# A change to a kernel

A Trainium2 kernel in Tile. Each change is traced through the code before it is run; then its result is given, and at the end why.

## The inputs

From the reference program:

~~~python
D_MODEL = 2048
BATCH = 1
SEQ = 256
DEPTH = 1
GDN_HEADS = 8
GDN_HEAD_DIM = 128
GDN_WIDTH = GDN_HEADS * GDN_HEAD_DIM
GDN_CONV = 4
GDN_CHUNK = 64
MOBA_HEADS = 8
MOBA_HEAD_DIM = 128
MOBA_WIDTH = MOBA_HEADS * MOBA_HEAD_DIM
MOBA_BLOCK = 256
MOBA_TOPK = 3
MOBA_QBLOCK = 64
ROPE_THETA = 500000.0
ROPE_DIM = MOBA_HEAD_DIM // 4
D_FF = 5632
FFN_CONV = 3
NORM_EPS = 1e-6
NEG_INF = -1e30
IN_SPLITS = (3 * GDN_WIDTH, GDN_HEADS, GDN_HEADS, GDN_WIDTH, 3 * MOBA_WIDTH, D_MODEL, D_MODEL)
IN_DIM = sum(IN_SPLITS)
MIX_WIDTH = D_MODEL
POOL_WIDTH = MIX_WIDTH // 2
RWKV_WIDTH = MIX_WIDTH - POOL_WIDTH
POOL_WINDOWS = (2, 4, 8, 16)
N_POOL_GROUPS = len(POOL_WINDOWS)
POOL_GROUP = POOL_WIDTH // N_POOL_GROUPS
HEAD_SIZE = 64
N_RWKV_HEADS = RWKV_WIDTH // HEAD_SIZE
D_DECAY_LORA = 64
D_AAA_LORA = 64
D_MV_LORA = 32
D_GATE_LORA = 160
D_FF_2 = 4 * D_MODEL
D_PLE = 256
GN_EPS = 64e-5
SHIFT_WIDTH = 3 * RWKV_WIDTH + D_DECAY_LORA + D_AAA_LORA + D_GATE_LORA
def setup_inputs(seed=0):
    out = dict(first_inputs(seed))
    for name, value in second_inputs(seed + 1).items():
        if name != "x":
            out[name + "_2"] = value
    return out
def setup_inputs(seed=0):
    import zlib
    import numpy as np
    out = dict(_drawn_inputs(seed))
    spreads = {}
    factors = {'ln1': 3.78,
     'gdn_norm': 6.972,
     'ln2': 3.351,
     'ffn_conv_bias': 6.657,
     'attn_norm_2': 3.914,
     'k_k_2': 59.2,
     'k_a_2': 3.153,
     'gn_g_2': 60.472,
     'gn_b_2': 63.992,
     'mlp_norm_2': 12.21,
     'ple_norm_2': 200.0,
     'final_norm_2': 21.348,
     'pool_scale_2': 3.318,
     'p_2': 8.0,
     'w_ple_gate_2': 8.0,
     'w_ple_proj_2': 8.0}
    for name, (base, spread) in spreads.items():
        noise = np.random.default_rng([zlib.crc32(name.encode()), seed]).standard_normal(out[name].shape)
        drawn = base * np.exp(spread * noise) if base else spread * noise
        out[name] = jnp.asarray(drawn.astype(out[name].dtype))
    for name, factor in factors.items():
        out[name] = (out[name] * factor).astype(out[name].dtype)
    return out
~~~

## The kernel

This version passes the check below. Parts that the changes do not touch are left out, as marked.

~~~python
import math
from contextlib import ExitStack
import numpy as np
import concourse.bass as bass
import concourse.tile as tile
from concourse import mybir
from concourse._compat import with_exitstack
F32 = mybir.dt.float32
F32R = mybir.dt.float32r
I32 = mybir.dt.int32
AF = mybir.ActivationFunctionType
ALU = mybir.AluOpType
AX = mybir.AxisListType
T = 256
D = 2048
KT = 16
KC = 2
NEG = -1e30
WINDOWS = (2, 4, 8, 16)
def _const_tables():
    p = np.arange(128)[:, None]
    f = np.arange(128)[None, :]
    t0, t1, t2 = [], [], []
    def add(tables, name, a):
        for t in tables:
            t.append((name, np.broadcast_to(a, (128, a.shape[1])).astype(np.float32)))
# ... lines 27 to 37 left out
    add([t1], "freq", np.tile(inv, 8)[:, None])
    add([t1], "sgn", np.tile(np.repeat([-1.0, 1.0], 16), 4)[:, None])
# ... lines 40 to 51 left out
        out.append((np.ascontiguousarray(np.concatenate([a for _, a in tab], axis=1)), cols))
    return out
CONSTS = _const_tables()
_t0 = float(np.float32(np.round(2 * math.pi * 2 ** 6) / 2 ** 6))
_t1 = float(np.round((2 * math.pi - _t0) * 2 ** 20) / 2 ** 20)
TWO_PI = (_t0, _t1, float(np.float32(2 * math.pi - _t0 - _t1)))
PI_LO = 3.1415925
PARAMS = [
# ... lines 60 to 64 left out
PROW, NROW = {}, []
for _i, _ps in enumerate(PARAMS):
    _o = 0
    for _n, _r in _ps:
        PROW[_n] = (_i, _o)
        _o += _r
    NROW.append(_o)
NPT = [-(-r // 128) for r in NROW]
def lockstep(gens):
    gens = list(gens)
    while gens:
        gens = [g for g in gens if next(g, gens) is not gens]
def flat(ap):
    names = " ".join(f"a{i}" for i in range(len(ap.shape)))
    return ap.rearrange(f"{names} -> ({names})")
@with_exitstack
def two_blocks_kernel(ctx: ExitStack, tc: tile.TileContext, I: dict, out: bass.AP, dbg=None):
    nc = tc.nc
    dbg = dbg or {}
    cpool = ctx.enter_context(tc.tile_pool(name="cpool", bufs=1))
    wraw = ctx.enter_context(tc.tile_pool(name="wraw", bufs=3))
    whi = ctx.enter_context(tc.tile_pool(name="whi", bufs=3))
    wlo = ctx.enter_context(tc.tile_pool(name="wlo", bufs=3))
    tmp = ctx.enter_context(tc.tile_pool(name="tmp", bufs=2))
    dram = ctx.enter_context(tc.tile_pool(name="dram", bufs=1, space=bass.MemoryType.DRAM))
    phase = ExitStack()
    quad = phase.enter_context(tc.tile_pool(name="quad", bufs=1))
    pp = ctx.enter_context(tc.tile_pool(name="pp", bufs=2, space=bass.MemoryType.PSUM))
    ps = ctx.enter_context(tc.tile_pool(name="ps", bufs=4, space=bass.MemoryType.PSUM))
    act, mm = nc.scalar.activation, nc.tensor.matmul
    tt, stt, ts = nc.vector.tensor_tensor, nc.vector.scalar_tensor_tensor, nc.vector.tensor_scalar
    tabs = {}
    def load_consts(i, pool, queue):
        a, cols = CONSTS[i]
        t = pool.tile([128, a.shape[1]], F32, tag=f"C{i}", name=f"C{i}", bufs=1)
        queue.dma_start(t, I[f"consts{i}"])
        for name, (o, w) in cols.items():
            tabs[name] = t[:, o:o + w]
    PT = [(quad, cpool)[i].tile([128, NPT[i] * 128], F32, tag=f"PT{i}", name=f"PT{i}") for i in range(2)]
    x = cpool.tile([128, KT, T], F32, tag="x", name="x")
    def c(name, lo=0, hi=128):
        return tabs[name][lo:hi]
    load_consts(0, cpool, nc.sync)
    ident, one = c("ident"), c("one")
    def prm(name, i, lo=0, hi=128, n=1):
        t, o = PROW[name]
        return PT[t][lo:hi, o + i:o + i + n]
    cnt = [0]
    def nm(s):
        cnt[0] += 1
        return f"{s}_{cnt[0]}"
    def Q(i, dt=F32, shape=(128, 4, T), name="q"):
        return quad.tile(list(shape), dt, tag=f"Q{i}", name=nm(name))
    def tm(tag, F, dt=F32, bufs=2, p=128, pool=None):
        shape = [p] + (list(F) if isinstance(F, (tuple, list)) else [F])
        return (pool or tmp).tile(shape, dt, tag=tag, name=nm(tag), bufs=bufs)
    def wk(tag, F, dt=F32, bufs=2, p=128):
        return tm(tag, F, dt, bufs, p, quad)
    def psum(F=512, p=128):
        shape = [p] + (list(F) if isinstance(F, (tuple, list)) else [F])
        return ps.tile(shape, F32, tag="ps", name=nm("ps"))
    def dump(name, ap):
        if name in dbg:
            nc.sync.dma_start(dbg[name], ap)
    xtok = [[Q(4 * i + q, shape=(128, 512), name="xtok") for q in range(4)] for i in range(2)]
    stq = [Q(8 + i, shape=(128, NPT[i], 128), name="stage") for i in range(2)]
    def load_param(name, rows, queue):
        t, o = PROW[name]
        src = flat(I[name])
        full = src.shape[0] // 128
        r = 0
        while r < full:
            g = o + r
            n = min(full - r, 128 - g % 128)
            queue.dma_start(stq[t][g % 128:g % 128 + n, g // 128],
                            src[r * 128:(r + n) * 128].rearrange("(a b) -> a b", b=128))
            r += n
        rem = src.shape[0] - full * 128
        if rem:
            g = o + full
            queue.dma_start(stq[t][g % 128:g % 128 + 1, g // 128, :rem], src[full * 128:].rearrange("(a b) -> a b", a=1))
    def place_params(t, i, n):
        pt = psum()
        nc.tensor.transpose(pt[:, :n], stq[t][:n, i], ident[:n, :n])
        act(PT[t][:, i * 128:i * 128 + n], pt[:, :n], AF.Copy)
    def other_params():
        t, o = PROW["mu_shift_2"]
        nc.gpsimd.memset(stq[1][:, (o + 26) // 128], 0.0)
        for ps_ in PARAMS:
            for name, rows in ps_:
                if name != "gdn_conv":
                    load_param(name, rows, nc.sync)
        for t in range(2):
            for i in range(NPT[t]):
                place_params(t, i, min(128, NROW[t] - 128 * i))
    ln_rows = tm("nacc", (2, T), bufs=1)[:16, 0, :128]
    nc.scalar.dma_start(ln_rows, I["ln1"].rearrange("o (a b) -> (o a) b", b=128))
    for q in range(4):
        for i in range(2):
            nc.sync.dma_start(xtok[i][q], I["x"][0, i * 128:(i + 1) * 128, q * 512:(q + 1) * 512])
    load_consts(1, quad, nc.scalar)
    load_param("gdn_conv", 96, nc.scalar)
    def rsqrt(dst, src, t):
        ts(out=t.bitcast(I32), in0=src.bitcast(I32), scalar1=1, scalar2=None, op0=ALU.logical_shift_right)
        ts(out=dst.bitcast(I32), in0=t.bitcast(I32), scalar1=-1, scalar2=0x5F3759DF, op0=ALU.mult, op1=ALU.add)
        for f in (3.0, 12.0, 768.0):
            tt(out=t, in0=dst, in1=dst, op=ALU.mult)
            tt(out=t, in0=t, in1=src, op=ALU.mult)
            stt(dst, t, -f, dst, ALU.add, ALU.mult)
        ts(out=dst, in0=dst, scalar1=-1.0 / 8192, scalar2=None, op0=ALU.mult)
    def tiny(shape):
        return tm("tiny", shape, bufs=8)
    def spread(col):
        p2 = psum()
        for i in range(2):
            mm(p2[:, i * 128:(i + 1) * 128], col[:, i:i + 1].to_broadcast([128, 128]), ident, start=(i == 0), stop=True,
               skip_group_check=True)
        rb = tm("rstd", T)
        act(rb, p2[:, :T], AF.Copy)
        return rb
    class Norm:
        def __init__(self, w, w2=None):
            self.w, self.w2 = w, w2
            self.h = cpool.tile([128, KT, T], F32R, tag="xh", name=nm("xh"))
            self.l = cpool.tile([128, KT, T], F32R, tag="xl", name=nm("xl"))
            self.acc = tm("nacc", (2, T), bufs=1)
        def square(self, j, k, add, **kw):
            if k == 0:
                act(self.acc[:, j], x[:, k], AF.Square, **kw)
            else:
                sq = tm("nsq", T, bufs=2)
                act(sq, x[:, k], AF.Square, **kw)
                add(out=self.acc[:, j], in0=self.acc[:, j], in1=sq, op=ALU.add)
        def split(self, k):
            s, w = x[:, k], self.w(k)
            act(self.h[:, k], s, AF.Identity, scale=w)
            stt(self.l[:, k], s, w, self.h[:, k].bitcast(F32), ALU.mult, ALU.subtract)
        def squares(self, k):
            self.square(0, k, nc.gpsimd.tensor_tensor)
            if self.w2 is not None:
                self.square(1, k, tt, scale=self.w2(k))
        def tile(self, k):
            self.split(k)
            self.squares(k)
        def mean(self, j):
            p = psum()
            for i in range(2):
                mm(p[:, i:i + 1], self.acc[:, j, i * 128:(i + 1) * 128], one, start=(i == 0), stop=True,
                   skip_group_check=True)
            m = tiny(2)
            ts(out=m, in0=p[:, :2], scalar1=1.0 / D, scalar2=None, op0=ALU.mult)
            return m
        def finish(self):
            m, r = self.mean(0), tiny(2)
            ts(out=m, in0=m, scalar1=1e-6, scalar2=None, op0=ALU.add)
            rsqrt(r, m, tiny(2))
            return r
        def ops(self):
            return [(self.h[:, k], self.l[:, k]) for k in range(KT)]
    def load_w(W, k0, nk, c0, ncol):
        r = wraw.tile([128, nk, ncol], F32, tag="raw", name=nm("raw"))
        nc.sync.dma_start(r, W[k0 * 128:(k0 + nk) * 128, c0:c0 + ncol].rearrange("(t p) c -> p t c", p=128))
        h = whi.tile([128, nk, ncol], F32R, tag="hi", name=nm("hi"))
        act(h, r, AF.Copy)
        l = wlo.tile([128, nk, ncol], F32R, tag="lo", name=nm("lo"))
        tt(out=l, in0=r, in1=h.bitcast(F32), op=ALU.subtract)
        return h, l
    def group(W, k0, ops, c0, widths, evac):
        nk = len(ops)
        P = pp.tile([128, 4, T], F32, tag="pp", name=nm("pp"))
        ncol = sum(widths)
        kn = max(KC, min(16, 1024 // ncol // 2 * 2))
        for kc in range(0, nk, kn):
            n = min(kn, nk - kc)
            h, l = load_w(W, k0 + kc, n, c0, ncol)
            for j in range(n):
                k = kc + j
                xh, xl = ops[k]
                o = 0
                for m, w in enumerate(widths):
                    first = k == 0 and (m % 2 == 0 or widths[m - 1] < w)
                    last = k == nk - 1
                    mm(P[:w, m], h[:, j, o:o + w], xh, start=first, stop=False, skip_group_check=True)
                    mm(P[:w, m], h[:, j, o:o + w], xl, start=False, stop=False, skip_group_check=True)
                    mm(P[:w, m], l[:, j, o:o + w], xh, start=False, stop=last, skip_group_check=True)
                    o += w
        for m, w in enumerate(widths):
            evac(m, P[:w, m])
    F4 = (128,) * 4
    def split(hi, lo, src):
        act(hi, src, AF.Copy)
        tt(out=lo, in0=src, in1=hi.bitcast(F32), op=ALU.subtract)
    pt = psum()
    nc.tensor.transpose(pt[:, :16], ln_rows, ident[:16, :16])
    ln1 = tm("fa", KT, bufs=1)
    nc.vector.tensor_copy(ln1, pt[:, :16])
    n1 = Norm(lambda k: ln1[:, k:k + 1])
    for k in range(KT):
        if k % 2 == 0:
            p = psum((2, T))
        for i in range(2):
            nc.tensor.transpose(p[:, k % 2, i * 128:(i + 1) * 128], xtok[i][k // 4][:, k % 4 * 128:k % 4 * 128 + 128], ident)
        if k % 2 == 1:
            nc.vector.tensor_copy(x[:, k - 1:k + 1], p)
            n1.split(k - 1)
            n1.split(k)
    for k in range(KT):
        n1.squares(k)
    r1 = spread(n1.finish())
    place_params(0, 0, 96)
    w_in = I["w_in"][0]
    xs = n1.ops()
    def conv_silu(dst, p, f):
        pad = tm("pad", T + 16)
        nc.gpsimd.memset(pad[:, :3], 0.0)
        tt(out=pad[:, 3:T + 3], in0=p, in1=r1, op=ALU.mult)
        a = tm("cva", T, bufs=3)
        act(a, pad[:, 3:T + 3], AF.Identity, scale=prm("gdn_conv", 72 + f))
        for j in range(3):
            stt(a, pad[:, j:j + T], prm("gdn_conv", 24 * j + f), a, ALU.mult, ALU.add)
        act(dst, a.rearrange("p (a b) -> p a b", a=2), AF.Silu)
    LO, HI = slice(0, 64), slice(64, 128)
    kq, vv = {}, {}
    def gdn_proj(half):
        kq[half] = [Q(3 * half + j, shape=(128, 2, 2, 2, 128), name="gdkq") for j in range(2)]
        vv[half] = Q(3 * half + 2, name="gdv")
        for j, part in enumerate("qkv"):
            f0 = 8 * j + 4 * half
            def ev(m, p):
                if part == "v":
                    dst = vv[half][:, m].rearrange("p (a b) -> p a b", a=2)
                else:
                    dst = kq[half][m // 2][:, m % 2, :, 1 - j]
                conv_silu(dst, p, f0 + m)
            group(w_in, 0, xs, f0 * 128, F4, ev)
    zs = {}
    def z_proj(half):
        dst = Q(6 + half, name="zs")
        zs[half] = dst
        def ev(m, p):
            t = tm("cva", T, bufs=3)
            tt(out=t, in0=p, in1=r1, op=ALU.mult)
            act(dst[:, m], t, AF.Silu)
        group(w_in, 0, xs, 3088 + half * 512, F4, ev)
    oah = [Q(8 + i, F32R, name="oah") for i in range(2)]
    oal = [Q(10 + i, F32R, name="oal") for i in range(2)]
    G = wk("G", (8, 2, 8), bufs=1)
    beta, gc, eg, kds, nbe, g, t0, t1 = (G[:, i] for i in range(8))
    def gdn_gates():
        ab = tm("cva", T, bufs=3)[:16]
        group(w_in, 0, xs, 3072, (16,), lambda m, p: tt(out=ab, in0=p, in1=r1[:16], op=ALU.mult))
        hp = tm("hp", (2, 8), bufs=1)
        nc.gpsimd.dma_start(hp[:, 0], I["gdn_a_log"][0:1, :].to_broadcast([128, 8]))
        nc.gpsimd.dma_start(hp[:, 1], I["gdn_dt_bias"][0:1, :].to_broadcast([128, 8]))
        abt = tm("abt", (2, 16), bufs=1)
        p = psum()
        for i in range(2):
            nc.tensor.transpose(p[:, i * 16:(i + 1) * 16], ab[:, i * 128:(i + 1) * 128], ident[:16, :16])
        nc.vector.tensor_copy(abt, p[:, :32].rearrange("p (a b) -> p a b", a=2))
        act(t0, abt[:, :, 0:8], AF.Exp, scale=-1.0)
        ts(out=t0, in0=t0, scalar1=1.0, scalar2=None, op0=ALU.add)
        nc.vector.reciprocal(beta, t0)
        y = tm("y8", (2, 8), bufs=1)
        tt(out=y, in0=abt[:, :, 8:16], in1=hp[:, 1:2].to_broadcast([128, 2, 8]), op=ALU.add)
        ts(out=t0, in0=y, scalar1=0.0, scalar2=None, op0=ALU.max)
        stt(t1, t0, -2.0, y, ALU.mult, ALU.add)
        act(t1, t1, AF.Exp)
        sa = tm("sa8", (2, 8), bufs=1)
        s2 = tm("s28", (2, 8), bufs=1)
        ts(out=s2, in0=t1, scalar1=2.0, scalar2=None, op0=ALU.add)
        nc.vector.reciprocal(s2, s2)
        tt(out=sa, in0=t1, in1=s2, op=ALU.mult)
        tt(out=s2, in0=sa, in1=sa, op=ALU.mult)
        ts(out=t1, in0=s2, scalar1=2.0 / 17, scalar2=2.0 / 15, op0=ALU.mult, op1=ALU.add)
        for d in (13, 11, 9, 7, 5, 3, 1):
            tt(out=t1, in0=t1, in1=s2, op=ALU.mult)
            ts(out=t1, in0=t1, scalar1=2.0 / d, scalar2=None, op0=ALU.add)
        tt(out=t1, in0=t1, in1=sa, op=ALU.mult)
        tt(out=t0, in0=t0, in1=t1, op=ALU.add)
        ea = tm("ea8", 8, bufs=1)
        act(ea, hp[:, 0], AF.Exp)
        for i in range(2):
            stt(g[:, i], t0[:, i], -1.0, ea, ALU.mult, ALU.mult)
        p = psum()
        mm(p[:, 0:16], c("upper"), g, start=True, stop=True)
        mm(p[:, 16:32], c("ones"), g, start=False, stop=True, skip_group_check=True)
        nc.vector.tensor_copy(gc, p[:, 0:16].rearrange("p (a b) -> p a b", a=2))
        act(eg, gc, AF.Exp)
        tt(out=kds, in0=p[:, 16:32].rearrange("p (a b) -> p a b", a=2), in1=gc, op=ALU.subtract)
        act(kds, kds, AF.Exp)
        stt(nbe, beta, -1.0, eg, ALU.mult, ALU.mult)
    def gdn_scales(half):
        p = psum()
        for m in range(4):
            sq = wk("E", (2, 2, 128), bufs=1)
            act(sq, kq[half][m // 2][:, m % 2], AF.Square)
            for i in range(2):
# ... lines 362 to 366 left out
        ts(out=n, in0=p[:, :16].rearrange("p (a b c) -> p a b c", a=2, b=2), scalar1=1e-6, scalar2=None, op0=ALU.add)
        F = tm("gsc", (6, 2, 4))
        rsqrt(F[:, 0:2], n, tiny((2, 2, 4)))
        rk, rq, bk, kdr, nber, egq = (F[:, i] for i in range(6))
        ts(out=rq, in0=rq, scalar1=128 ** -0.5, scalar2=None, op0=ALU.mult)
        tt(out=bk, in0=beta[:, :, hs], in1=rk, op=ALU.mult)
        tt(out=kdr, in0=kds[:, :, hs], in1=rk, op=ALU.mult)
        tt(out=nber, in0=nbe[:, :, hs], in1=rk, op=ALU.mult)
        tt(out=egq, in0=eg[:, :, hs], in1=rq, op=ALU.mult)
# ... lines 376 to 392 left out
        tt(out=mg, in0=ga.unsqueeze(2).to_broadcast([128, 2, 2, 128]), in1=pb, op=ALU.mult)
# ... lines 394 to 399 left out
        pt = psum((4, 128))
# ... lines 401 to 409 left out
    def gdn_post(h, scales, pre):
        half, m = divmod(h, 4)
        rk, rq, bk, kdr, nber, egq = scales
        KQ = kq[half][m // 2][:, m % 2]
# ... lines 414 to 424 left out
        ot = wk("e", (2, 128))
# ... lines 426 to 439 left out
        tt(out=ot[:, 1], in0=pv[:, 1], in1=qs, op=ALU.add)
# ... lines 441 to 445 left out
        ts(out=so, in0=so, scalar1=1.0 / 128, scalar2=1e-6, op0=ALU.mult, op1=ALU.add)
# ... lines 447 to 451 left out
        pt = psum()
# ... lines 453 to 459 left out
    def gdn_half(half):
        sc = gdn_scales(half)
        pre = [gdn_pre(4 * half + m, sc) for m in range(4)]
        Z = inverse16([p[0][:, 0] for p in pre], 2)
        lockstep(gdn_inverse(pre[m:m + 2], Z[:, m:m + 2]) for m in (0, 2))
        for m in (0, 2):
            lockstep(gdn_post(4 * half + m + i, sc, pre[m + i]) for i in range(2))
    def inverse16(At, n):
# ... lines 468 to 470 left out
        s1 = dram.tile([nh * n, 8 * step], F32, tag="s1", name=nm("s1"), bufs=2)
        s2 = dram.tile([2, npart, 256], F32, tag="s2", name=nm("s2"), bufs=2)
        U, Y = (wk(t, T)[:npart].rearrange("p (a b) -> p a b", a=16) for t in ("Ei", "Ei"))
# ... lines 474 to 478 left out
        for t in range(1, 16):
            w = wk("ivp", (16, 16))[:npart, :t, :t]
            tt(out=w, in0=Y[:, :t, :t], in1=U[:, :t, t:t + 1].rearrange("p a b -> p b a").to_broadcast([npart, t, t]),
               op=ALU.mult)
            nc.vector.tensor_reduce(Y[:, :t, t], w, axis=AX.X, op=ALU.add, negate=True)
        nc.sync.dma_start(s2[1], Y.rearrange("p a b -> p (a b)"))
        nc.gpsimd.tensor_copy(U, Y.rearrange("p a b -> p b a"))
        nc.sync.dma_start(s2[0], U.rearrange("p a b -> p (a b)"))
        Z = wk("Z", (nh, n, 2, 16), bufs=1)
        for j in range(2):
            s = s2[j]
            nc.sync.dma_start(Z[:, :, :, j].rearrange("p a b c -> p (a b) c"), bass.AP(tensor=s.tensor, offset=s.offset,
                                                     ap=[[16, 128], [2048, nh * n], [1, 16]]))
        return Z
    def inverse64(At, Z, tag, first=()):
        n = len(At)
        X = wk(tag, (n, 2, 64))
        nc.gpsimd.tensor_tensor(out=X.rearrange("p n j (b t) -> p (n j) b t", t=16),
                                in0=Z.rearrange("p n j t -> p (n j) t").unsqueeze(2).to_broadcast([128, 2 * n, 4, 16]),
                                in1=c("bm16").rearrange("p (b t) -> p b t", t=16).unsqueeze(1)
                                .to_broadcast([128, 2 * n, 4, 16]), op=ALU.mult)
        yield
        for w in (16, 32):
# ... lines 502 to 505 left out
            P = wk("ivp", (n, 64))
            tt(out=P, in0=pq, in1=c(f"lv{w}").unsqueeze(1).to_broadcast([128, n, 64]), op=ALU.mult)
            yield
            pd = psum((n, 2, 64))
            for i in range(n):
                for s in (LO, HI):
                    mm(pd[s, i, 1], P[s, i], X[s, i, 1], start=(i == 0), stop=True, skip_group_check=True)
                    if w == 16 or s in first:
                        mm(pd[s, i, 0], X[s, i, 1], P[s, i], start=False, stop=True, skip_group_check=True)
            if w == 32:
                return X, pd
            tt(out=X, in0=X, in1=pd, op=ALU.subtract)
            yield
    def gdn_inverse(pre, Z):
        At = [p[0][:, 0, i] for p in pre for i in range(2)]
        X, pd = yield from inverse64(At, Z.rearrange("p h n j t -> p (h n) j t"), "X", (LO,))
        tt(out=X[LO, :, 0], in0=X[LO, :, 0], in1=pd[LO, :, 0], op=ALU.subtract)
        for s in (LO, HI):
            for h in range(2):
                o = slice(2 * h, 2 * h + 2)
                tt(out=pre[h][0][s, 0, :, s], in0=X[s, o, 1], in1=pd[s, o, 1], op=ALU.subtract)
        yield
        pq = psum((4, 64))
        for i in range(4):
            mm(pq[HI, i], At[i][LO, HI], X[LO, i, 0], start=(i == 0), stop=True, skip_group_check=True)
        P = wk("ivp", (4, 64))
        act(P[HI], pq[HI], AF.Copy)
        yield
        pd = psum((4, 64))
        for i in range(4):
            mm(pd[LO, i], P[HI, i], At[i][HI, HI], start=(i == 0), stop=True, skip_group_check=True)
        for h in range(2):
            act(pre[h][0][LO, 0, :, HI], pd[LO, 2 * h:2 * h + 2], AF.Copy, scale=-1.0)
        yield
    rope = tm("nacc", (2, T), bufs=1)[:32]
    posi = tm("nsq", T, dt=I32, bufs=2)[:32]
    nc.gpsimd.dma_start(posi, I["positions"][0:1, :].to_broadcast([32, T]))
    ang = tm("cva", T, bufs=3)[:32]
    nc.vector.tensor_copy(ang, posi)
    ts(out=ang, in0=ang, scalar1=c("freq", 0, 32), scalar2=None, op0=ALU.mult)
    for j, shift in ((0, 0.25), (1, 0.0)):
        n = tm("cva", T, bufs=3)[:32]
        ts(out=n, in0=ang, scalar1=1.0 / (2 * math.pi), scalar2=shift, op0=ALU.mult, op1=ALU.add)
        ts(out=n, in0=n, scalar1=12582912.0, scalar2=None, op0=ALU.add)
        ts(out=n, in0=n, scalar1=12582912.0, scalar2=None, op0=ALU.subtract)
        r = rope[:, j]
        stt(r, n, -TWO_PI[0], ang, ALU.mult, ALU.add)
        for part in TWO_PI[1:]:
            stt(r, n, -part, r, ALU.mult, ALU.add)
        if j == 0:
            ts(out=r, in0=r, scalar1=math.pi / 2, scalar2=None, op0=ALU.add)
        ts(out=r, in0=r, scalar1=PI_LO, scalar2=-PI_LO, op0=ALU.min, op1=ALU.max)
        act(r, r, AF.Sin)
    ts(out=rope[:, 1], in0=rope[:, 1], scalar1=c("sgn", 0, 32), scalar2=None, op0=ALU.mult)
    def rotate(d):
        sh = tm("cva", T, bufs=3)[:32]
        nc.vector.stream_shuffle(sh, d, [(i + 16) % 32 for i in range(32)])
        nc.gpsimd.tensor_tensor(out=d, in0=d, in1=rope[:, 0], op=ALU.mult)
        nc.gpsimd.tensor_tensor(out=sh, in0=sh, in1=rope[:, 1], op=ALU.mult)
        nc.gpsimd.tensor_tensor(out=d, in0=d, in1=sh, op=ALU.add)
    qb = {}
    def attn_proj(half):
        qb[half] = [Q((12, 0)[half] + j, name="qb") for j in range(3)]
        for j in range(3):
            dst = qb[half][j]
            def ev(m, p):
                tt(out=dst[:, m], in0=p, in1=r1, op=ALU.mult)
                if j < 2:
                    rotate(dst[:32, m])
            group(w_in, 0, xs, 4112 + 1024 * j + 512 * half, F4, ev)
    obh, obl = {}, {}
    def attn_head(h):
# ... lines 578 to 585 left out
        s = wk("A", (4, 128))
        tt(out=s[:, 0:4:2], in0=p[:, 0:4:2], in1=c("amask").unsqueeze(1).to_broadcast([128, 2, 128]), op=ALU.add)
        act(s[:, 1], p[:, 1], AF.Copy)
        mx, sm = tiny(2), tiny(2)
        rng = ((0, 0, 1), (1, 1, 3))
        for i, a, b in rng:
            nc.vector.tensor_reduce(mx[:, i:i + 1], s[:, a:b], axis=AX.XY, op=ALU.max)
        ts(out=mx, in0=mx, scalar1=-(128 ** -0.5), scalar2=None, op0=ALU.mult)
        for i, a, b in rng:
            act(s[:, a:b], s[:, a:b], AF.Exp, scale=128 ** -0.5, bias=mx[:, i:i + 1], accum_out=sm[:, i:i + 1])
        nc.vector.reciprocal(sm, sm)
        for i, a, b in rng:
            ts(out=s[:, a:b], in0=s[:, a:b], scalar1=sm[:, i:i + 1], scalar2=None, op0=ALU.mult)
        pt, pv = psum((4, 128)), psum((4, 128))
        for j in range(3):
            nc.tensor.transpose(pt[:, j], s[:, j], ident)
        for i in range(2):
            nc.tensor.transpose(pv[:, i], v[:, i * 128:(i + 1) * 128], ident)
        pT, vT = wk("X", (3, 128)), wk("ivp", (2, 128))
        nc.vector.tensor_copy(pT, pt[:, :3])
        act(vT, pv[:, :2], AF.Copy)
        po = psum()
        mm(po[:, :128], vT[:, 0], pT[:, 0], start=True, stop=True)
        mm(po[:, 128:T], vT[:, 0], pT[:, 1], start=False, stop=False, skip_group_check=True)
        mm(po[:, 128:T], vT[:, 1], pT[:, 2], start=False, stop=True, skip_group_check=True)
        split(obh[half][:, m], obl[half][:, m], po[:, :T])
    gdn_proj(0)
    gdn_gates()
    other_params()
    z_proj(0)
    gdn_half(0)
    gdn_proj(1)
    z_proj(1)
    gdn_half(1)
    attn_proj(0)
    for h in range(4):
        attn_head(h)
    attn_proj(1)
    for h in range(4, 8):
        attn_head(h)
    sg = {}
    def gate(col, j):
        dst = sg[j] = Q(7, name="sg")
        def ev(m, p):
            t = tm("cva", T, bufs=3)
            tt(out=t, in0=p, in1=r1, op=ALU.mult)
            act(dst[:, m], t, AF.Sigmoid)
        group(w_in, 0, xs, col + 512 * j, F4, ev)
    def pairs(hs, ls):
        return [(h[:, m], l[:, m]) for h, l in zip(hs, ls) for m in range(4)]
    mg, mh, ml = {}, {}, {}
    oab = pairs(oah, oal)
    for j in range(4):
        gate(7184, j)
        mg[j] = Q((12, 13, 14, 15)[j], name="mg")
        group(I["w_branch_a"][0], 0, oab, 512 * j, F4,
              lambda m, p: tt(out=mg[j][:, m], in0=p, in1=sg[j][:, m], op=ALU.mult))
    obb = pairs([obh[i] for i in range(2)], [obl[i] for i in range(2)])
    for j in range(4):
        gate(9232, j)
        mh[j] = Q((8, 9, 10, 11)[j], F32R, name="mh")
        def ev(m, p):
            if m == 0:
                ml[j] = Q((0, 1, 2, 3)[j], F32R, name="ml")
            t = tm("cva", T, bufs=3)
            tt(out=t, in0=p, in1=sg[j][:, m], op=ALU.mult)
            tt(out=t, in0=t, in1=mg[j][:, m], op=ALU.add)
            split(mh[j][:, m], ml[j][:, m], t)
        group(I["w_branch_b"][0], 0, obb, 512 * j, F4, ev)
    def residual(W, k0, ops, norm=None, each=None):
        for j in range(4):
            def ev(m, p):
                k = 4 * j + m
                tt(out=x[:, k], in0=x[:, k], in1=p, op=ALU.add)
                if norm is not None:
                    norm.tile(k)
            group(W, k0, ops, 512 * j, F4, ev)
    n2 = Norm(lambda k: prm("ln2", k))
    residual(I["w_out"][0], 0, pairs([mh[j] for j in range(4)], [ml[j] for j in range(4)]), n2)
    r2 = spread(n2.finish())
    for k in range(KT):
        dump(f"x1_{k}", x[:, k])
    RING = ((4, 5), (6, 7), (12, 13), (14, 15), (8, 9), (10, 11), (0, 1))
    w_up, w_down = I["w_up"][0], I["w_down"][0]
    hid = {}
    xs = n2.ops()
    def conv3(p, f):
        pad = tm("pad", T + 16)
        nc.gpsimd.memset(pad[:, :2], 0.0)
        tt(out=pad[:, 2:T + 2], in0=p, in1=r2, op=ALU.mult)
        a = tm("cva", T, bufs=3)
        act(a, pad[:, 2:T + 2], AF.Identity, scale=prm("ffn_conv", 176 + f), bias=prm("ffn_conv_bias", f))
        for j in range(2):
            stt(a, pad[:, j:j + T], prm("ffn_conv", 88 * j + f), a, ALU.mult, ALU.add)
        return a
    def up1(i):
        sgq = Q(2 + i % 2, name="sgq")
        group(w_up, 0, xs, 512 * i, F4, lambda m, p: act(sgq[:, m], conv3(p, 4 * i + m), AF.Silu))
        hh, hl = (Q(s, F32R, name="hid") for s in RING[i % 7])
        hid[i] = (hh, hl)
        def ev(m, p):
            a = conv3(p, 44 + 4 * i + m)
            tt(out=a, in0=a, in1=sgq[:, m], op=ALU.mult)
            split(hh[:, m], hl[:, m], a)
        group(w_up, 0, xs, 5632 + 512 * i, F4, ev)
    def hidden(a, b):
        return pairs([hid[i][0] for i in range(a, b)], [hid[i][1] for i in range(a, b)])
    n3 = Norm(lambda k: fa[:, k:k + 1], lambda k: prm("final_norm", k))
    fa = tm("fa", KT, bufs=1)
    tt(out=fa, in0=prm("final_norm", 0, n=KT), in1=prm("attn_norm_2", 0, n=KT), op=ALU.mult)
# ... lines 696 to 706 left out
    quad = phase.enter_context(tc.tile_pool(name="mix", bufs=1))
    r3 = n3.finish()
    m4, r4 = n3.mean(1), tiny(2)
    tt(out=m4, in0=m4, in1=r3, op=ALU.mult)
    tt(out=m4, in0=m4, in1=r3, op=ALU.mult)
    ts(out=m4, in0=m4, scalar1=1e-6, scalar2=None, op0=ALU.add)
    rsqrt(r4, m4, tiny(2))
    tt(out=r4, in0=r4, in1=r3, op=ALU.mult)
    r4 = spread(r4)
    r3 = spread(r3)
    xs = n3.ops()
# ... lines 718 to 722 left out
    ts(out=omu, in0=prm("mu_shift_2", 0, n=27), scalar1=-1.0, scalar2=1.0, op0=ALU.mult, op1=ALU.add)
    oka = tm("oka", 8, bufs=1)
    ts(out=oka, in0=prm("k_a_2", 0, n=8), scalar1=-1.0, scalar2=1.0, op0=ALU.mult, op1=ALU.add)
    def shift(dst, p, f, n=128):
        pad = tm("pad", T + 16)[:n]
        nc.gpsimd.memset(pad[:, :1], 0.0)
        tt(out=pad[:, 1:T + 1], in0=p, in1=r4[:n], op=ALU.mult)
        t = tm("cva", T, bufs=3)[:n]
        act(t, pad[:, 1:T + 1], AF.Identity, scale=omu[:n, f:f + 1])
        stt(dst, pad[:, :T], prm("mu_shift_2", f, 0, n), t, ALU.mult, ALU.add)
    lt = [wk("Ei", T), wk("Ei", T), wk("dl0", (2, T), bufs=1)[:, 0]]
    def ev_lora(m, p):
        n = (128, 128, 32)[m]
        shift(lt[m][:n], p, 24 + m, n)
        if m == 0:
            act(lt[m][:64], lt[m][:64], AF.Tanh)
        else:
            act(lt[m][:n], lt[m][:n], AF.Sigmoid)
    group(w_in2, 0, xs, 4096, (128, 128, 32), ev_lora)
    load_consts(2, quad, nc.sync)
    LW, GW, GV = ([wk(t, (4, 128), bufs=4).rearrange("p a b -> p (a b)") for _ in range(2)] for t in ("L0", "L0", "L1"))
    for q in range(2):
        cols = slice(512 * q, 512 * q + 512)
        for t, lo, hi, src in ((LW, 0, 64, I["w_up_2"][0, :, cols]), (LW, 64, 128, I["a_up_2"][0, :, cols]),
                               (GW, 0, 128, I["g_up_2"][0, 0:128, cols]), (GV, 0, 32, I["g_up_2"][0, 128:160, cols])):
# ... lines 748 to 764 left out
    def rkv_proj(half):
        for j in range(3):
            f0 = 8 * j + 4 * half
            def ev(m, p):
                rkv[j, half, m] = wk(f"v{half}{m}" if j == 2 else f"rk{j}{m}", T, bufs=1)
                shift(rkv[j, half, m], p, f0 + m)
            group(w_in2, 0, xs, 1024 + 128 * f0, F4, ev)
    two = c("bones")[:, 0:128:64]
    def head_sums(p, m, src):
        for i in range(2):
            o = 4 * m + 2 * i
            mm(p[:, o:o + 2], src[:, i * 128:(i + 1) * 128], two, start=(m == i == 0), stop=True, skip_group_check=True)
    def head_spread(p, f, start=True):
        for i in range(2):
            for j, s in enumerate((LO, HI)):
                mm(p[s, i * 128:(i + 1) * 128], f[:, 2 * i + j:2 * i + j + 1].to_broadcast([128, 64]), ident,
                   start=(start and i == 0), stop=True, skip_group_check=True)
    rwh, rwl = [], []
    sides = ((LO, 0, LO, HI), (HI, 1, HI, LO))
    def c4(ap):
        return ap.rearrange("p (a b) -> p a b", a=4)
# ... lines 786 to 793 left out
        ts(out=n, in0=p[:, :16], scalar1=1e-24, scalar2=None, op0=ALU.max)
# ... lines 795 to 802 left out
    def rwkv_pre1(half, m, spread, pre):
# ... lines 804 to 807 left out
        E = wk("E", (4, 65))
# ... lines 809 to 813 left out
        PC = wk("PC", (4, 1), bufs=4)
# ... lines 815 to 817 left out
        L = [wk("L0", (4, 128), bufs=4), wk("L1", (4, 128), bufs=4)]
        BK = wk("BK", (4, 128))
# ... lines 820 to 830 left out
        GB = wk("GB", (4, 128), bufs=4)
# ... lines 832 to 850 left out
        SV = wk("SV", (4, 2, 64), bufs=4)
# ... lines 852 to 856 left out
        tt(out=v, in0=v, in1=pb[:, :T], op=ALU.mult)
# ... lines 858 to 860 left out
        pt = psum((4, 128))
        for i in range(4):
            nc.tensor.transpose(pt[:, i], bh[:, i], ident)
        BT = wk("BT", (4, 128), bufs=4)
# ... lines 865 to 867 left out
    def rwkv_inverse(m, pre, Z):
        GB = pre[2]
        X, pd = yield from inverse64([GB[:, i] for i in range(4)], Z[:, m], ("X", "BK")[m % 2])
        for s in (LO, HI):
            tt(out=GB[s, :, s], in0=X[s, :, 1], in1=pd[s, :, 1], op=ALU.subtract)
        yield
    def rwkv_chunk(j, pre, y):
        PC, L, GB, SV, BT = pre
# ... lines 876 to 878 left out
        R = wk("R", 64, bufs=4)
# ... lines 880 to 909 left out
        ts(out=n, in0=p[:, :16], scalar1=1.0 / 64, scalar2=64e-5, op0=ALU.mult, op1=ALU.add)
# ... lines 911 to 924 left out
    def rwkv_inverses(pre):
        Z = inverse16([p[2] for p in pre], 4)
        lockstep(rwkv_inverse(m, pre[m], Z) for m in range(4))
    def rwkv_chunks(half, pre):
        for j in range(4):
            for m in range(4):
                rwkv_chunk(j, pre[m], sw[4 * half + m])
    def pool_half(q):
        dh = [tm("nacc", (2, T), F32R, bufs=1), wk("dh", (2, T), F32R, bufs=1)]
        dl = [wk(f"dl{g}", (2, T), F32R, bufs=1) for g in range(2)]
        def ev(m, p):
            g, o = divmod(m, 2)
            win = WINDOWS[2 * q + g]
            u = tm("pad", T + 16)
            nc.gpsimd.memset(u[:, :16], 0.0)
            tt(out=u[:, 16:], in0=p, in1=r4, op=ALU.mult)
            s, w = u, 1
            while w < win:
                s2 = tm("pool", T + 16, bufs=2)
                nc.gpsimd.memset(s2[:, :16], 0.0)
                nc.gpsimd.tensor_tensor(out=s2[:, 16:], in0=s[:, 16:], in1=s[:, 16 - w:T + 16 - w], op=ALU.add)
                s, w = s2, 2 * w
            e = s[:, 16:32]
            tt(out=e, in0=e, in1=c(f"pc{win}"), op=ALU.mult)
            tt(out=e, in0=e, in1=u[:, 16:32], op=ALU.subtract)
            e = s[:, 32:]
            stt(e, e, 1.0 / win, u[:, 32:], ALU.mult, ALU.subtract)
            split(dh[g][:, o], dl[g][:, o], s[:, 16:])
        group(w_in2, 0, xs, 512 * q, F4, ev)
        for g in range(2):
            def ev2(m, p):
                f = 4 * q + 2 * g + m
                sc, hi = prm("pool_scale_2", f), dh[g][:, m]
                act(hi, p, AF.Copy, scale=sc)
                stt(dl[g][:, m], p, sc, hi.bitcast(F32), ALU.mult, ALU.subtract)
            ops = [(dh[g][:, i], dl[g][:, i]) for i in range(2)]
            group(I["pool_w_2"][0, 2 * q + g], 0, ops, 0, (128, 128), ev2)
        residual(I["w_out_2"][0], 4 * q, [(dh[g][:, i], dl[g][:, i]) for g in range(2) for i in range(2)])
    rkv_proj(0)
# ... lines 964 to 976 left out
    residual(I["w_out_2"][0], 12, list(zip(rwh[4:], rwl[4:])), n5)
    r5 = spread(n5.finish())
    for k in range(KT):
        dump(f"x4_{k}", x[:, k])
    phase.close()
    phase = ExitStack()
    quad = phase.enter_context(tc.tile_pool(name="ff2", bufs=1))
    xs = n5.ops()
    hid = {}
    w_up, w_down = I["w_ffn_up_2"][0], I["w_ffn_down_2"][0]
    ptok = Q(0, shape=(128, 2, T), name="ptok")
    nc.gpsimd.dma_start(ptok, I["p_2"][0, 0].rearrange("(a p) b -> p a b", p=128))
    peh, pel = wk("peh", (2, T), F32R, bufs=1), wk("pel", (2, T), F32R, bufs=1)
    pt = psum((2, T))
    for j in range(2):
        for i in range(2):
            nc.tensor.transpose(pt[:, j, i * 128:(i + 1) * 128], ptok[:, i, j * 128:(j + 1) * 128], ident)
    split(peh, pel, pt)
    pe = [(peh[:, j], pel[:, j]) for j in range(2)]
    def up2(i):
        hh, hl = (Q(s, F32R, name="hid") for s in (2 * (i % 7), 2 * (i % 7) + 1))
        hid[i] = (hh, hl)
        def ev(m, p):
            t = tm("cva", T, bufs=3)
            tt(out=t, in0=p, in1=r5, op=ALU.mult)
            stt(t, t, 0.0, t, ALU.max, ALU.mult)
            split(hh[:, m], hl[:, m], t)
        group(w_up, 0, xs, 512 * i, F4, ev)
    n6 = Norm(lambda k: prm("ple_norm_2", k))
    for i in range(16):
        up2(i)
        if i % 4 == 0 and i:
            residual(w_down, 4 * (i - 4), hidden(i - 4, i))
    residual(w_down, 48, hidden(12, 16), n6)
    for k in range(KT):
        dump(f"x5_{k}", x[:, k])
    r6 = spread(n6.finish())
    xs = n6.ops()
    pr = [Q(4 + j, name="pr") for j in range(4)]
    for j in range(4):
        group(I["w_ple_proj_2"][0], 0, pe, 512 * j, F4, lambda m, p: act(pr[j][:, m], p, AF.Copy))
    acc = tm("nacc", (2, T), bufs=1)
    ot = {}
    for j in range(4):
        xo = Q((8, 9)[j % 2], name="xo")
        def ev(m, p):
            k = 4 * j + m
            t = tm("cva", T, bufs=3)
            tt(out=t, in0=p, in1=r6, op=ALU.mult)
            act(t, t, AF.Sigmoid)
            tt(out=t, in0=t, in1=pr[j][:, m], op=ALU.mult)
            tt(out=x[:, k], in0=x[:, k], in1=t, op=ALU.add)
            act(xo[:, m], x[:, k], AF.Identity, scale=prm("final_norm_2", k))
            sq = acc[:, 0] if k == 0 else tm("nsq", T, bufs=2)
            act(sq, x[:, k], AF.Square)
            if k:
                nc.gpsimd.tensor_tensor(out=acc[:, 0], in0=acc[:, 0], in1=sq, op=ALU.add)
        group(I["w_ple_gate_2"][0], 0, xs, 512 * j, F4, ev)
        for i in range(2):
            pt = psum((4, 128))
            for m in range(4):
                nc.tensor.transpose(pt[:, m], xo[:, m, i * 128:(i + 1) * 128], ident)
            o = ot[i, j] = wk(f"ot{i}{j}", 512, bufs=1)
            nc.vector.tensor_copy(o, pt.rearrange("p a b -> p (a b)"))
    p = psum()
    for i in range(2):
        mm(p[:, i:i + 1], acc[:, 0, i * 128:(i + 1) * 128], one, start=(i == 0), stop=True, skip_group_check=True)
    n, rf = tiny(2), tiny(2)
    ts(out=n, in0=p[:, :2], scalar1=1.0 / D, scalar2=1e-6, op0=ALU.mult, op1=ALU.add)
    rsqrt(rf, n, tiny(2))
    for i in range(2):
        for j in range(4):
            o = ot[i, j]
            if j % 2:
                act(o, o, AF.Copy, scale=rf[:, i:i + 1])
            else:
                ts(out=o, in0=o, scalar1=rf[:, i:i + 1], scalar2=None, op0=ALU.mult)
            (nc.sync, nc.scalar)[i].dma_start(out[0, i * 128:(i + 1) * 128, 512 * j:512 * (j + 1)], o)
    phase.close()
_INS = ["x", "positions", "ln1", "w_in", "gdn_conv", "gdn_a_log", "gdn_dt_bias", "gdn_norm", "w_branch_a",
        "w_branch_b", "w_out", "ln2", "w_up", "ffn_conv", "ffn_conv_bias", "w_down", "final_norm", "p_2",
        "attn_norm_2", "w_in_2", "mu_shift_2", "pool_w_2", "pool_scale_2", "w0_2", "w_up_2", "a0_2", "a_up_2",
        "g_up_2", "k_k_2", "k_a_2", "r_k_2", "gn_g_2", "gn_b_2", "w_out_2", "mlp_norm_2", "w_ffn_up_2",
        "w_ffn_down_2", "ple_norm_2", "w_ple_gate_2", "w_ple_proj_2", "final_norm_2"]
_OUTS = [((1, 256, 2048), "float32")]
def kernel(**inputs):
    import concourse.bacc as _bacc
    from concourse.bass_utils import run_bass_kernel_spmd as _run
    nc = _bacc.Bacc("TRN2", target_bir_lowering=False, num_devices=1)
    arrays, I = {}, {}
    def give(name, a):
        arrays[f"in_{name}_dram"] = a
        I[name] = nc.dram_tensor(f"in_{name}_dram", a.shape, mybir.dt.from_np(a.dtype), kind="ExternalInput").ap()
    for name in _INS:
        give(name, np.ascontiguousarray(inputs[name]))
    for i, (a, _) in enumerate(CONSTS):
        give(f"consts{i}", a)
    out = nc.dram_tensor("out_0_dram", _OUTS[0][0], F32, kind="ExternalOutput").ap()
# ... lines 1075 to 1079 left out
~~~

## The check

Each version is built for the chip and then run in the instruction-level simulator with its race detector on. The run must end, and the outputs must be finite and agree with the reference within bounds. A version can fail by a data race, a semaphore race, a deadlock, NaN or inf, wrong values, a read of memory that it has not written, or a refusal by the build. The simulator fills memory that was never written with NaN and refuses most reads of bytes that still belong to an earlier tile. Tile gives a tile its slot at its first write; tiles of one tag take their slots in the order in which the code first writes them, while other ready work may be reordered; a deadlock over slots is found when the kernel is built.

## Change 1, to the kernel above

~~~diff
--- before.py
+++ after.py
@@ -229,13 +229,15 @@
         l = wlo.tile([128, nk, ncol], F32R, tag="lo", name=nm("lo"))
         tt(out=l, in0=r, in1=h.bitcast(F32), op=ALU.subtract)
         return h, l
-    def group(W, k0, ops, c0, widths, evac):
+    def group(W, k0, ops, c0, widths, evac, before=None):
         nk = len(ops)
         P = pp.tile([128, 4, T], F32, tag="pp", name=nm("pp"))
         ncol = sum(widths)
         kn = max(KC, min(16, 1024 // ncol // 2 * 2))
         for kc in range(0, nk, kn):
             n = min(kn, nk - kc)
+            if before is not None:
+                before(kc)
             h, l = load_w(W, k0 + kc, n, c0, ncol)
             for j in range(n):
                 k = kc + j
@@ -259,19 +261,22 @@
     ln1 = tm("fa", KT, bufs=1)
     nc.vector.tensor_copy(ln1, pt[:, :16])
     n1 = Norm(lambda k: ln1[:, k:k + 1])
-    for k in range(KT):
-        if k % 2 == 0:
-            p = psum((2, T))
-        for i in range(2):
-            nc.tensor.transpose(p[:, k % 2, i * 128:(i + 1) * 128], xtok[i][k // 4][:, k % 4 * 128:k % 4 * 128 + 128], ident)
-        if k % 2 == 1:
-            nc.vector.tensor_copy(x[:, k - 1:k + 1], p)
-            n1.split(k - 1)
-            n1.split(k)
-    for k in range(KT):
-        n1.squares(k)
-    r1 = spread(n1.finish())
-    place_params(0, 0, 96)
+    r1 = None
+    def place_x(k):
+        p = psum((2, T))
+        for j in range(2):
+            o = (k + j) % 4 * 128
+            for i in range(2):
+                nc.tensor.transpose(p[:, j, i * 128:(i + 1) * 128], xtok[i][k // 4][:, o:o + 128], ident)
+        nc.vector.tensor_copy(x[:, k:k + 2], p)
+        for j in range(2):
+            n1.split(k + j)
+    def finish_n1():
+        nonlocal r1
+        for k in range(KT):
+            n1.squares(k)
+        r1 = spread(n1.finish())
+        place_params(0, 0, 96)
     w_in = I["w_in"][0]
     xs = n1.ops()
     def conv_silu(dst, p, f):
@@ -295,8 +300,10 @@
                     dst = vv[half][:, m].rearrange("p (a b) -> p a b", a=2)
                 else:
                     dst = kq[half][m // 2][:, m % 2, :, 1 - j]
+                if r1 is None:
+                    finish_n1()
                 conv_silu(dst, p, f0 + m)
-            group(w_in, 0, xs, f0 * 128, F4, ev)
+            group(w_in, 0, xs, f0 * 128, F4, ev, place_x if r1 is None else None)
     zs = {}
     def z_proj(half):
         dst = Q(6 + half, name="zs")
@@ -1015,43 +1022,53 @@
     pr = [Q(4 + j, name="pr") for j in range(4)]
     for j in range(4):
         group(I["w_ple_proj_2"][0], 0, pe, 512 * j, F4, lambda m, p: act(pr[j][:, m], p, AF.Copy))
-    acc = tm("nacc", (2, T), bufs=1)
-    ot = {}
-    for j in range(4):
-        xo = Q((8, 9)[j % 2], name="xo")
+    acc = tm("nacc", (2, T), bufs=1)[:, 0]
+    ot = [wk(f"ot{i}", D, bufs=1) for i in range(2)]
+    parts = ((0, 4), (4, 4), (8, 4), (12, 2), (14, 2))
+    sums = []
+    for g, (k0, nk) in enumerate(parts):
+        xo = Q((8, 9)[g % 2], name="xo")
         def ev(m, p):
-            k = 4 * j + m
+            k = k0 + m
             t = tm("cva", T, bufs=3)
             tt(out=t, in0=p, in1=r6, op=ALU.mult)
             act(t, t, AF.Sigmoid)
-            tt(out=t, in0=t, in1=pr[j][:, m], op=ALU.mult)
+            tt(out=t, in0=t, in1=pr[k // 4][:, k % 4], op=ALU.mult)
             tt(out=x[:, k], in0=x[:, k], in1=t, op=ALU.add)
             act(xo[:, m], x[:, k], AF.Identity, scale=prm("final_norm_2", k))
-            sq = acc[:, 0] if k == 0 else tm("nsq", T, bufs=2)
+            sq = acc if k == 0 else tm("nsq", T, bufs=2)
             act(sq, x[:, k], AF.Square)
-            if k:
-                nc.gpsimd.tensor_tensor(out=acc[:, 0], in0=acc[:, 0], in1=sq, op=ALU.add)
-        group(I["w_ple_gate_2"][0], 0, xs, 512 * j, F4, ev)
+            if k == 0 or k >= 14:
+                sums.append(sq)
+            else:
+                nc.gpsimd.tensor_tensor(out=acc, in0=acc, in1=sq, op=ALU.add)
+        group(I["w_ple_gate_2"][0], 0, xs, 128 * k0, (128,) * nk, ev)
+        if g == len(parts) - 1:
+            p = psum()
+            for i in range(2):
+                for n, sq in enumerate(sums):
+                    mm(p[:, i:i + 1], sq[:, i * 128:(i + 1) * 128], one, start=(i == n == 0), stop=(n == len(sums) - 1),
+                       skip_group_check=True)
+            n, rf = tiny(2), tiny(2)
+            ts(out=n, in0=p[:, :2], scalar1=1.0 / D, scalar2=1e-6, op0=ALU.mult, op1=ALU.add)
+            rsqrt(rf, n, tiny(2))
         for i in range(2):
             pt = psum((4, 128))
-            for m in range(4):
+            for m in range(nk):
                 nc.tensor.transpose(pt[:, m], xo[:, m, i * 128:(i + 1) * 128], ident)
-            o = ot[i, j] = wk(f"ot{i}{j}", 512, bufs=1)
-            nc.vector.tensor_copy(o, pt.rearrange("p a b -> p (a b)"))
-    p = psum()
-    for i in range(2):
-        mm(p[:, i:i + 1], acc[:, 0, i * 128:(i + 1) * 128], one, start=(i == 0), stop=True, skip_group_check=True)
-    n, rf = tiny(2), tiny(2)
-    ts(out=n, in0=p[:, :2], scalar1=1.0 / D, scalar2=1e-6, op0=ALU.mult, op1=ALU.add)
-    rsqrt(rf, n, tiny(2))
-    for i in range(2):
-        for j in range(4):
-            o = ot[i, j]
-            if j % 2:
+            o, src = ot[i][:, 128 * k0:128 * (k0 + nk)], pt[:, :nk].rearrange("p a b -> p (a b)")
+            if g < len(parts) - 1:
+                nc.vector.tensor_copy(o, src)
+            else:
+                ts(out=o, in0=src, scalar1=rf[:, i:i + 1], scalar2=None, op0=ALU.mult)
+    for j, (a, b) in enumerate(((0, 512), (512, 1024), (1024, 1536), (1536, D))):
+        for i in range(2):
+            o = ot[i][:, a:min(b, 128 * parts[-1][0])]
+            if i == 0:
                 act(o, o, AF.Copy, scale=rf[:, i:i + 1])
             else:
                 ts(out=o, in0=o, scalar1=rf[:, i:i + 1], scalar2=None, op0=ALU.mult)
-            (nc.sync, nc.scalar)[i].dma_start(out[0, i * 128:(i + 1) * 128, 512 * j:512 * (j + 1)], o)
+            nc.sync.dma_start(out[0, i * 128:(i + 1) * 128, a:b], ot[i][:, a:b])
     phase.close()
 _INS = ["x", "positions", "ln1", "w_in", "gdn_conv", "gdn_a_log", "gdn_dt_bias", "gdn_norm", "w_branch_a",
         "w_branch_b", "w_out", "ln2", "w_up", "ffn_conv", "ffn_conv_bias", "w_down", "final_norm", "p_2",
~~~

### Trace

1. The hunks in diff order.
   - `group` gains `before=None`, called as `before(kc)` ahead of `load_w`.
   - The top-level loop over `KT` (transposes, split, squares, `spread`, `place_params(0, 0, 96)`) becomes two functions, `place_x(k)` and `finish_n1()`, with `r1 = None`. It touches the `ps` tag, xtok (Q0 to Q7), `x`, `xh`/`xl`, `n1.acc` (tag "nacc", bufs=1), "nsq", "tiny", "rstd" and PT0.
   - `gdn_proj`: `ev` calls `finish_n1()` while `r1 is None`, and the first group gets `place_x`.
   - The tail: five groups of 4, 4, 4, 2, 2 tiles, `ot` as two tiles of 2048 columns, `sums` matmuls, scaling in the last group, and all output DMAs on `nc.sync`.

2. `before`. With `F4`, `ncol` is 512, so `kn = max(2, min(16, 1024 // 512 // 2 * 2))` = 2, and `kc` takes 0, 2, ..., 14. `place_x(0)` handles tiles 0 and 1, `place_x(6)` handles 6 and 7, and `place_x(14)` handles 14 and 15. For k=6, `o` is 256 then 384 in `xtok[i][1]`; both tiles of a pair share `k // 4` because k is even. `n1.split` fills `h` and `l` for both before the matmuls of the same `kc` read `ops[k]`. All sixteen tiles are covered.

3. Names. `r1 = None` is bound in the kernel function and `nonlocal r1` rebinds that cell. `conv_silu` reads it after `finish_n1()`, so it gets the spread tile. For j=0 the fourth-tile hook is chosen while `r1` is None; for j=1 it is a tile, so `before` is None. `n1.split` is not repeated.

4. Do the Q slots survive? `kq[0]` takes tags Q0 and Q1, and those hold `xtok[0][0]` and `xtok[0][1]`. Their first writes are in `conv_silu`, in the evacuation loop, after all eight `place_x` calls have been traced. The xtok readers do not depend on `kq`, so those slots free. `place_params(0, 0, 96)` reads `stq[0]` in Q8, loaded by `load_param("gdn_conv", 96, nc.scalar)` near the top, and it is traced before `prm("gdn_conv", ...)` is read. No obstacle here.

5. What moved across what? `n1.squares` used to run at top level directly after the splits. It now runs inside `gdn_proj(0)`, which is called at `gdn_proj(0)` after the definition of `attn_head`. Between the old and new places lies top-level code that executes: the rope block, `rope = tm("nacc", (2, T), bufs=1)[:32]` through `ts(out=rope[:, 1], ...)`. It uses tags "nacc", "nsq" and "cva".

6. Tag "nacc" in pool `tmp` has one slot. Its first users, in order of first write in the new code:
   - `ln_rows`, written by `nc.scalar.dma_start(ln_rows, ...)`, last read by `nc.tensor.transpose(pt[:, :16], ln_rows, ...)`. It frees early.
   - `rope`, first written by `stt(r, n, -TWO_PI[0], ang, ...)` with `r = rope[:, j]`.
   - `n1.acc`, first written by `act(self.acc[:, j], x[:, k], AF.Square)` at k=0 inside `finish_n1`.
   `Norm.__init__` calls `tm` for `acc` earlier than rope, but a slot is taken at the first write, so that does not put it ahead. In the old code the order was `ln_rows`, `n1.acc`, `rope`, and `n1.acc` ended with `self.mean(0)` before rope needed the slot.

7. When does `rope` release its slot? Its last accesses are in `rotate`: `nc.gpsimd.tensor_tensor(out=d, in0=d, in1=rope[:, 0], op=ALU.mult)` and the `rope[:, 1]` line. They run in `attn_proj(0)` and `attn_proj(1)`. There `d` is `dst[:32, m]`, written by `tt(out=dst[:, m], in0=p, in1=r1, op=ALU.mult)`.

8. The chain therefore reads: first write of `n1.acc` waits for the release of `rope`; that waits for the last `rotate`; that reads `dst`, a product with `r1`; `r1` is `spread(n1.finish())`; `finish` calls `mean(0)`, whose `mm` reads `self.acc[:, j, ...]`. The wait returns to its own start. Could reordering rescue it, letting `n1.acc` be written before rope? Tiles of one tag are first written in the code's order, so rope comes first on any schedule. Could a second slot exist? Both calls say `bufs=1`. The cycle holds.

9. Tags "nsq" and "cva" under the same move: `posi` ends at `nc.vector.tensor_copy(ang, posi)`, and `ang` and `n` end in the rope block. None depends on `r1`, so only "nacc" closes a loop.

10. Tail, space and shapes: `ot` is 2 tiles of 2048 × 4 = 8 KiB, against 8 of 2 KiB before, so the total is equal. With widths (128, 128), `ncol` is 256 and `kn` is 4, so a weight tile stays 4 × 256 floats. `first` is true for m=0, and m=1 writes other columns of that 2 KiB bank.

11. Tail, sums: `sums` holds `acc` (tiles 0 to 13, added on GpSimd) and the two "nsq" tiles of k=14 and k=15. "nsq" has 2 slots and nothing takes a third afterwards. The `mm` group starts only at i=n=0; column 1's first matmul has `start=False` and finds its bit clear, since the Trainium skill's PSUM page says a first matmul clears the bits of the whole bank and a later one overwrites where the bit is clear.

12. Tail, scaling: for j=3, `o` is columns 1536 to 1792, because `min(2048, 128 * 14)` = 1792; columns 1792 to 2048 were scaled by `ts(out=o, in0=src, scalar1=rf[:, i:i + 1], ...)`. Each column is scaled once. VectorE takes one PSUM tensor there, and the pointer scalar lies in SBUF. Every one of `ot`'s 2048 columns is written before the DMA.

13. Left-out lines (`gdn_pre`, `gdn_post`, `attn_head` and others) do not bear on the cycle, which is complete in printed code. Weighing: the tail holds, the hook holds, and the move of `finish_n1` behind the rope block ties the single "nacc" slot into a cycle on every schedule. The forecast is that slot allocation would find no way forward and the build would report a deadlock before anything runs.

Verdict before the run: it deadlocks (chance of passing: 3 in 100).

### Result

The version deadlocked.

~~~text
DeadlockException: Deadlock detected!
Tile pad_89_563 (needed by I-564, InstMemset from kernel.py::284) is waiting for a slot of tag 'pad' of pool 'tmp' (bufs=2); all of that tag's slots are held by pad_85_545, pad_87_554.
Tile pool_3143_22979 (needed by I-22980, InstMemset from kernel.py::951) is waiting for a slot of tag 'pool' of pool 'tmp' (bufs=2); all of that tag's slots are held by pool_3139_22957, pool_3141_22968.
Tile nacc_16_115 (needed by I-471, InstActivation from kernel.py::193) is waiting for a slot of tag 'nacc' of pool 'tmp' (bufs=1); all of that tag's slots are held by nacc_22_121.
Tile nsq_65_478 (needed by I-479, InstActivation from kernel.py::196) is waiting for a slot of tag 'nsq' of pool 'tmp' (bufs=2); all of that tag's slots are held by nsq_63_472, nsq_64_475.
Tile pp_126_858 (needed by I-865, InstMatmult from kernel.py::249) is waiting for a slot of tag 'pp' of pool 'pp' (bufs=2); all of that tag's slots are held by pp_30_150, pp_93_581.
Tile hi_137_951 (needed by I-952, InstActivation from kernel.py::228) is waiting for a slot of tag 'hi' of pool 'whi' (bufs=3); all of that tag's slots are held by hi_128_861, hi_131_891, hi_134_921.
Tile raw_145_1039 (needed by I-1040, InstDMACopy from kernel.py::226) is waiting for a slot of tag 'raw' of pool 'wraw' (bufs=3); all of that tag's slots are held by raw_136_949, raw_139_979, raw_142_1009.
If the tiles on a line above must be live at the same time, raise bufs= for their tag or give some of them another tag.
  line 1092, in kernel: with tile.TileContext(nc) as tc:
~~~

## Trying a fix

Step 8 found this cycle: `nacc_16_115`, needed by I-471, is `n1.acc`, and `nacc_22_121` is `rope`. The other lines are knock-on waits. The repair must finish the norm before rope's first write; moving the `gdn_proj(0)` call does so without another slot.

~~~diff
--- before.py
+++ after.py
@@ -545,4 +545,5 @@
             act(pre[h][0][LO, 0, :, HI], pd[LO, 2 * h:2 * h + 2], AF.Copy, scale=-1.0)
         yield
+    gdn_proj(0)
     rope = tm("nacc", (2, T), bufs=1)[:32]
     posi = tm("nsq", T, dt=I32, bufs=2)[:32]
@@ -617,5 +618,4 @@
         mm(po[:, 128:T], vT[:, 1], pT[:, 2], start=False, stop=True, skip_group_check=True)
         split(obh[half][:, m], obl[half][:, m], po[:, :T])
-    gdn_proj(0)
     gdn_gates()
     other_params()
~~~

The order on "nacc" becomes `ln_rows`, `n1.acc`, `rope`, as before the change, and `n1.acc` ends in `mean(0)`, which needs nothing of rope. Every name that `gdn_proj(0)` reads is bound above the new call, and no space is added. "cva" and "nsq" still drain in order. The remaining risk is a fault in the hook or the tail. Chance of passing: 90 in 100.

The patched version passed the check.

The patched version passed, so the build finds an order for all slots and the hook and tail hold in the simulator; it was not run on a chip. It cures the fault. "must finish the norm before rope's first write" is too strong: another tag for `rope`, if space allows, would also break the cycle. Given up: the rope block's "cva" tiles now queue behind those of `gdn_proj(0)`.

## Why change 1 failed

The deciding rule is the check's own: tiles of one tag are first written in the order of the code, and `bufs=1` leaves "nacc" one slot. A tile placed ahead that needs, before its last read, a result of the tile behind it can never hand the slot over.

Before the change, the top-level squares and `finish` stood above the rope block, so the norm's tile was done before `rope` was written.

On a chip. The build stops while the instructions are being ordered, so no program exists and nothing reaches a chip.

The trace in hindsight. The forecast was right, and steps 6 to 8 decided it. Step 3 has false words: "the fourth-tile hook" is `place_x`, which places two tiles on each of eight trips. Step 10's "stays 4 × 256 floats" holds for the size alone: the gate's weight tile was 2 × 512 floats before, and it is 4 × 256 only in the two short groups. Recounted and right: `kn` 2 and 4, 16 KiB for `ot` on both sides, 1792 for the clipped end of the last slice.

The message bears out step 6's point that creation does not take the slot: nacc_16 was created before nacc_22 yet waits for it. The patched version leaves the hook of step 2 and the tail of steps 10 to 12 as the change wrote them, so its pass agrees with those steps, though no run tested them alone. The deciding steps used no left-out line. The pass does not test step 9's word that only "nacc" closes a loop, since the patch also puts the rope block's "nsq" and "cva" tiles behind those of `gdn_proj(0)`.

To carry over. When a change moves the first write of a tile, list the tiles of its tag in the order of their new first writes. Then check that no tile finds all of the tag's slots held by tiles ahead of it whose last uses need, directly or through other tiles, a result of that tile.
